# A change to a kernel

A Trainium2 kernel in raw Bass. Each change is traced through the code before it is run; then its result is given, and at the end why.

## The inputs

From the reference program:

~~~python
D_MODEL = 1024
BATCH = 1
SEQ = 512
DEPTH = 1
N_Q_HEADS = 8
N_KV_HEADS = 2
HEAD_DIM = 64
ATTN_WIDTH = N_Q_HEADS * HEAD_DIM
WINDOW = 128
BLOCK = 128
CONV_WIDTH = D_MODEL - ATTN_WIDTH
CONV_K = 3
QKV_COLS = (N_Q_HEADS + 2 * N_KV_HEADS) * HEAD_DIM
IN_COLS = QKV_COLS + 3 * CONV_WIDTH
N_EXPERTS = 32
TOP_K = 4
D_FF = D_MODEL
SWIGLU_ALPHA = 1.702
SWIGLU_LIMIT = 7.0
MOE_BLOCK = 128
EPS = 1e-5
kernel_name = "hymba_conv_swa_sink_alibi_moe"
_drawn_inputs = setup_inputs
def setup_inputs(seed: int = 0) -> dict:
    key = jax.random.key(seed)
    ks = jax.random.split(key, 16)
    f32 = jnp.float32
    nrm = lambda k, shape, scale: jax.random.normal(k, shape, f32) * scale
    return {
        'x': nrm(ks[0], (BATCH, SEQ, D_MODEL), 1.0),
        'g_mix': 1.0 + nrm(ks[1], (DEPTH, D_MODEL), 0.02),
        'w_in': nrm(ks[2], (DEPTH, D_MODEL, IN_COLS), D_MODEL ** -0.5),
        'conv_w': nrm(ks[3], (DEPTH, CONV_K, CONV_WIDTH), CONV_K ** -0.5),
        'sinks': nrm(ks[4], (DEPTH, N_Q_HEADS), 0.5),
        'g_attn_out': 1.0 + nrm(ks[5], (DEPTH, ATTN_WIDTH), 0.02),
        'g_conv_out': 1.0 + nrm(ks[6], (DEPTH, CONV_WIDTH), 0.02),
        'w_out': nrm(ks[7], (DEPTH, D_MODEL, D_MODEL), D_MODEL ** -0.5),
        'g_ffn': 1.0 + nrm(ks[8], (DEPTH, D_MODEL), 0.02),
        'w_router': nrm(ks[9], (DEPTH, D_MODEL, N_EXPERTS), D_MODEL ** -0.5),
        'b_router': nrm(ks[10], (DEPTH, N_EXPERTS), 0.01),
        'w1': nrm(ks[11], (DEPTH, N_EXPERTS, D_MODEL, 2 * D_FF), D_MODEL ** -0.5),
        'b1': nrm(ks[12], (DEPTH, N_EXPERTS, 2 * D_FF), 0.02),
        'w2': nrm(ks[13], (DEPTH, N_EXPERTS, D_FF, D_MODEL), D_FF ** -0.5),
        'b2': nrm(ks[14], (DEPTH, N_EXPERTS, D_MODEL), 0.02),
        'g_final': 1.0 + nrm(ks[15], (D_MODEL,), 0.02),
    }
def setup_inputs(seed=0):
    import zlib
    import numpy as np
    out = dict(_drawn_inputs(seed))
    spreads = {}
    factors = {'b1': 6.77, 'b2': 7.859, 'g_final': 2.865}
    for name, (base, spread) in spreads.items():
        noise = np.random.default_rng([zlib.crc32(name.encode()), seed]).standard_normal(out[name].shape)
        drawn = base * np.exp(spread * noise) if base else spread * noise
        out[name] = __import__('jax').numpy.asarray(drawn.astype(out[name].dtype))
    for name, factor in factors.items():
        out[name] = (out[name] * factor).astype(out[name].dtype)
    return out
~~~

## The kernel

This version passes the check below. Parts that the changes do not touch are left out, as marked.

~~~python
from contextlib import ExitStack
import concourse.bass as bass
from concourse import mybir
F32 = mybir.dt.float32
F32R = mybir.dt.float32r
BF16 = mybir.dt.bfloat16
I32 = mybir.dt.int32
U32 = mybir.dt.uint32
ALU = mybir.AluOpType
ACT = mybir.ActivationFunctionType
AX_X = mybir.AxisListType.X
P = 128
D = 1024
SEQ = 512
TB = SEQ // P
KT = D // P
HEADS, KV_HEADS, HD = 8, 2, 64
GRP = HEADS // KV_HEADS
AW = HEADS * HD
CW = D - AW
CT = CW // P
CONV_K = 3
QKV = (HEADS + 2 * KV_HEADS) * HD
CONV_COLS = 3 * CW
QKV_TILES = QKV // P
E = 32
TOPK = 4
FF = 1024
SLOT = 2 * FF
W2_SLOTS = 4
W2_K = KT // W2_SLOTS
PER = KT + W2_SLOTS
RING = 16
# ... lines 34 to 39 left out
ROWS = SEQ * TOPK
# ... lines 41 to 44 left out
KINDS = "BBSS" + "BBSBSBS" * 4
BIG = [kind == "B" for kind in KINDS]
N_BIG = sum(BIG)
# ... lines 48 to 54 stand in the diff
W_OUT_EARLY = tuple(k for k in range(KT) if k not in W_OUT_LATE)
W_OUT_PLACES = dict(zip(W_OUT_EARLY + W_OUT_LATE, (6, 7, 4, 5, 0, 1, 2, 3)))
def head_place(h):
    return (h % 2) * (HEADS // 2) + h // 2
def place_head(at):
    return (at % (HEADS // 2)) * 2 + at // (HEADS // 2)
def layer_kernel(nc, x, g_mix, w_in, conv_w, sinks, g_attn_out, g_conv_out, w_out,
                 g_ffn, w_router, b_router, w1, b1, w2, b2, g_final, out):
    ctx = ExitStack()
    with ctx:
        def sb(name, shape, dt=F32):
            return ctx.enter_context(nc.sbuf_tensor(name, shape, dt))
        def sb_r(name, shape, offset, dt=F32R):
            return nc.alloc_sbuf_tensor_at(name, shape, dt, offset=offset)
        def sem(name):
            return ctx.enter_context(nc.semaphore(name))
        h2_dram = nc.dram_tensor("h2_rows", (ROWS, D), F32).ap()
# ... lines 72 to 74 left out
        X = sb("X", [P, TB, D])
# ... lines 76 to 78 left out
        actT = sb_r("actT", [P, 6, P], nc.sbuf_base - D * 4, F32)
# ... lines 80 to 82 left out
        ring2 = sb("ring2", [P, W2_SLOTS * SLOT])
        ring2_r = sb_r("ring2_r", [P, W2_SLOTS * SLOT], nc.sbuf_base - W2_SLOTS * SLOT * 4)
        assert nc.sbuf_base - ring_at == PER * SLOT * 4
        ring_a = sb_r("ring_a", [P, PER, SLOT], ring_at, F32)
        xnT = sb("xnT", [P, KT, SEQ])
        xnT_hi = sb_r("xnT_hi", [P, KT, SEQ], nc.sbuf_base - KT * SEQ * 4)
# ... lines 89 to 95 stand in the diff
        mixer = sb("mixer", [P, 3 * SLOT])
        mixer_r = sb_r("mixer_r", [P, 3, SLOT], nc.sbuf_base - 3 * SLOT * 4)
        ring_b = sb_r("ring_b", [P, RING - PER, SLOT], nc.sbuf_base - 3 * SLOT * 4, F32)
        early = sb("early", [P, 4 * SEQ + CONV_K - 1])
        bias_split = sb("bias_split", [3 * E, 2 * FF + D], BF16)
        expert_sel = sb("expert_sel", [3 * E, E], BF16)
        bias_sel = sb("bias_sel", [3 * E, 2, P], BF16)
        ident = sb("ident", [P, P])
# ... lines 104 to 106 left out
        upto = sb("upto", [E, E], BF16)
# ... lines 108 to 130 left out
        ranks = sb("ranks", [P, TB, E])
        own_rank = sb("own_rank", [P, 2])
        tok_value = sb("tok_value", [P, TB, 2], BF16)
        tok_static = sb("tok_static", [P, 2], I32)
        where = sb("where", [P, 2 * E])
        row_f = sb("row_f", [P, TB, TOPK])
        first_row = sb("first_row", [P, TB])
        smaller = sb("smaller", [P, TB, TOPK, TOPK])
# ... lines 139 to 145 stand in the diff
        own_bonus = sb("own_bonus", [E, 1])
        place_rank = sb("place_rank", [E, E])
        expert_no = sb("expert_no", [E, 1], BF16)
# ... lines 149 to 157 left out
        ps = ctx.enter_context(nc.psum_tensor("ps", [P, 8, 512], F32))
# ... lines 159 to 161 left out
        def weight_tile(m):
            if m < QKV_TILES:
                c0 = (AW, 0, P, 2 * P, 3 * P, AW + P)[m]
                raw, low, at = w_qkv_sb, w_lo_qkv, KT * QKV + (m % 2) * KT * P
            else:
                n, part = (m - QKV_TILES) // 3, (m - QKV_TILES) % 3
                c0 = (1, 2, 0)[part] * CW + n * P
                raw, low, at = w_conv_sb, w_lo_conv, ((n % 2) * 3 + part) * KT * P
# ... lines 170 to 195 left out
        picked = upper[:, TB * TOPK * E:].rearrange("p (t k e) -> p t k e", t=TB, k=TOPK)
        gathered = scores[:, 0:HEADS // 2, :].rearrange("p h s -> p (h s)")
        gated_y = normed
        glu_c, lin_c, sig, act_v = (xnT[:, 2 * n:2 * n + 2, :].rearrange("p k t -> p (k t)") for n in range(4))
        def ring(r, n=1):
            return ring_a[:, r:r + n, :] if r < PER else ring_b[:, r - PER:r - PER + n, :]
# ... lines 202 to 205 left out
        B_GLU, B_BOTH, B_LIN, B_Y, B_T = 0, 1, 2, 4, 6
# ... lines 207 to 212 left out
        slot_in = [sem(f"slot_in{r}") for r in range(RING)]
        dve_step, act_step, pool_step = sem("dve_step"), sem("act_step"), sem("pool_step")
        consts_ready, alibi_ready, biases_ready = sem("consts_ready"), sem("alibi_ready"), sem("biases_ready")
# ... lines 216 to 235 left out
        counts_done, nb_ready, prefix_done, ovf_ready, ovf_in = sem("counts_done"), sem("nb_ready"), sem("prefix_done"), sem("ovf_ready"), sem("ovf_in")
        list_written, slots_in, tok_ready = sem("list_written"), sem("slots_in"), sem("tok_ready")
        slots_ready, sel_ready = sem("slots_ready"), sem("sel_ready")
# ... lines 239 to 245 stand in the diff
        w2_begun, y_ready = sem("w2_begun"), sem("y_ready")
        lines_ready, overflow_begun = sem("lines_ready"), sem("overflow_begun")
        y_out = [sem(f"y_out{b}") for b in range(2)]
        rows_ovf, y_ovf = sem("rows_ovf"), sem("y_ovf")
# ... lines 250 to 253 left out
        def w1_slot(i, k):
            return i * PER - W2_SLOTS + k if i else k
        def w2_slot(i, k):
            return (i + 1) * PER + W2_SLOTS + k if i < E - 1 else E * PER - W2_SLOTS + k
        arrived = {}
        landed = [0] * RING
        for i in range(E + 1):
            firsts = [(w1_slot(i, k), 2) for k in range(0, KT, 2)] if i < E else []
            firsts += [(w2_slot(i - 1, k), 1) for k in range(W2_SLOTS)] if i else []
            for n, width_n in firsts:
                landed[n % RING] += 16
                for m in range(n, n + width_n):
                    arrived[m] = slot_in[n % RING], landed[n % RING]
        assert sorted(arrived) == list(range(E * PER))
        def spare_slot(c):
# ... lines 269 to 274 stand in the diff
        def expert_blocks(run):
            for i in range(E):
# ... lines 277 to 288 left out
        def _(sp):
# ... lines 290 to 326 left out
            def load_w1(e, k, r):
                src = w1[0, e].rearrange("(s p j) n -> p s (j n)", p=P, j=2)
                sp.dma_start(ring(r, 2).rearrange("p j n -> p (j n)"), src[:, k // 2, :]).then_inc(slot_in[r], 16)
            def load_w2(e, k, r):
                src = w2[0, e].rearrange("(s p k) n -> p s (k n)", p=P, k=W2_K)
                sp.dma_start(ring(r)[:, 0, :], src[:, k, :]).then_inc(slot_in[r], 16)
            def wait_free(n):
                sp.wait_ge(slot_used, USES * (n - RING + 1))
            def load(i, _parity):
# ... lines 336 to 339 left out
                for k in range(0, KT, 2):
                    n = w1_slot(i, k)
                    if n == 0:
                        sp.wait_ge(part_done, 3 * CT)
# ... lines 344 to 350 stand in the diff
                if i == 0:
                    return
                for k in range(W2_SLOTS):
                    n = w2_slot(i - 1, k)
                    wait_free(n)
                    load_w2(ids[i - 1], k, n % RING)
# ... lines 357 to 367 left out
            with sp.If(n_ovf < 1):
                for k in range(TOPK - 1):
                    sp.wait_ge(slot_used, USES * (w1_slot(E - 1, KT - 1) + 1))
# ... lines 371 to 373 left out
            def load_overflow(o, i):
                e = sp.value_load(ovf_row[0:1, bass.ds(o * OVF_W, 1)], min_val=0, max_val=E - 1)
                sp.wait_ge(slot_used, (o + E) * (PER * USES))
# ... lines 377 to 392 left out
        def _(pe):
            mm = pe.matmul
# ... lines 395 to 399 left out
            pe.wait_ge(consts_ready, 1)
# ... lines 401 to 421 left out
            def scores_of(n, g):
                k0 = 0 if n else 1
# ... lines 424 to 431 left out
                for j in range(2):
                    for odd in range(2):
                        h, half = GRP * g + 2 * j + odd, odd * HD
# ... lines 435 to 448 left out
            def attend(n):
                k0 = 0 if n else 1
# ... lines 451 to 456 left out
                for g in range(KV_HEADS):
                    for kb in range(k0, 2):
                        for odd in range(2):
                            at = odd * (HEADS // 2) + 2 * g
# ... lines 461 to 488 left out
            def out_proj(t, n):
# ... lines 490 to 498 left out
                for order, k in enumerate(W_OUT_EARLY + W_OUT_LATE):
                    if t == 0 and n == 0:
                        pe.wait_ge(wout_lo, order + 1)
                    half, c = k // CT, k % CT
                    bank = ps[:, 2 * n + half, :]
# ... lines 504 to 525 left out
            def router(t):
                pe.wait_ge(h2T_a, t + 1)
                pe.wait_ge(h2T_b, t + 1)
                if t == 0:
                    pe.wait_ge(small_in, 16 * 8)
                    pe.wait_ge(consts_ready, 3)
# ... lines 532 to 538 left out
            def rank(t):
                pe.wait_ge(chosen_ready, t + 1)
                if t == 0:
                    pe.wait_ge(consts_ready, 2)
# ... lines 543 to 570 left out
            mm(ps[0:E, 4, 0:1], chosen_cum[:, TB, :], ones_bf[:, 0:1], start=True, stop=True)
            mm(ps[0:E, 4, E:2 * E], ones_bf[:, 0:E], chosen_cum[:, TB, :], start=True, stop=True).then_inc(counts_done, 1)
            pe.wait_ge(sort_ready, 1)
            mm(ps[0:1, 5, 2 * E:3 * E], expert_no[:, :], in_place[:, :], start=True, stop=True)
            mm(ps[0:3 * E, 5, 3 * E:4 * E], ident_bf[:, :, :].rearrange("e s f -> e (s f)"), in_place[:, :], start=True, stop=True)
            mm(ps[:, 5, 4 * E:6 * E], ones_bf[0:E, :], diag[:, :, :].rearrange("e s f -> e (s f)"), start=True, stop=True).then_inc(order_done, 1)
# ... lines 577 to 607 stand in the diff
                           bias_split[:, at + half * 512:at + (half + 1) * 512], start=True, stop=False)
                for q in range(4 if big else 0):
# ... lines 610 to 629 stand in the diff
                       bias_split[:, 2 * FF + half * 512:2 * FF + (half + 1) * 512], start=True, stop=False).then_inc(w2_begun, 1 if big else 3)
                for q in range(4 if big else 0):
# ... lines 632 to 652 stand in the diff
                pe.wait_ge(cur_ready, i + 1)
# ... lines 654 to 660 stand in the diff
            def compute(i, parity):
                first_product(i, parity)
                if i == 1:
# ... lines 664 to 666 left out
                if i:
# ... lines 668 to 671 left out
                    second_product(i - 1, 1 - parity, B_Y)
                    turn_act_of(i)
            pe.wait_ge(biases_ready, 2)
            turn_block(0)
            expert_blocks(compute)
# ... lines 677 to 693 stand in the diff
        @block.vector
        def _(dve):
            v = nc.vector
            chain = [0]
            def then(ins):
                chain[0] += 1
                ins.then_inc(dve_step, 1)
                dve.wait_ge(dve_step, chain[0])
            def norm(src, dst, gain, std_col, r_col, done):
                then(v.reciprocal(stat[:, r_col:r_col + 1], stat[:, std_col:std_col + 1]))
                return v.scalar_tensor_tensor(out=dst, in0=src, scalar=stat[:, r_col:r_col + 1], in1=gain,
                                              op0=ALU.mult, op1=ALU.mult).then_inc(done, 1)
# ... lines 706 to 709 left out
            def low_xn(t):
                for b in range(2):
                    dve.wait_ge(xn_hi, 2 * t + b + 1)
                    half = slice(4 * b, 4 * b + 4)
                    v.tensor_tensor(xnT_lo[:, t, half, :], ps[:, 2 * (t % 2) + b, :].rearrange("p (k t) -> p k t", k=4),
                                    xnT_hi[:, half, t * P:(t + 1) * P].bitcast(F32), ALU.subtract).then_inc(xn_lo, 1)
# ... lines 716 to 726 left out
            def bias_rest(part):
                raw, at = bias_parts[part]
# ... lines 729 to 732 left out
            def bias_low(part):
                raw, at = bias_parts[part]
# ... lines 735 to 743 left out
            dve.sem_inc(proj_dve, 1)
# ... lines 745 to 761 left out
            def biased_scores(n, g):
# ... lines 763 to 770 left out
                else:
                    for odd in range(2):
                        at = slice(odd * GRP + 2 * g, odd * GRP + 2 * g + 2)
# ... lines 774 to 781 left out
            def low_mix(t):
                dve.wait_ge(mix_hi, t + 1)
                rows = slice(t * P, (t + 1) * P)
# ... lines 785 to 788 left out
            for n in range(TB):
                k0 = 0 if n else 1
# ... lines 791 to 860 left out
            def second_norm(t):
# ... lines 862 to 868 left out
                for j in range(2):
                    src, gain = (at.rearrange("p (s q j) -> p j s q", j=2, q=P)[:, j, :, :] for at in (X[:, t, :], gain_ffn[:, :]))
# ... lines 871 to 924 left out
            v.tensor_scalar(tok_static[:, :], ps[:, 5, 0:2], 16384.0, None, ALU.add).then_inc(tok_ready, 1)
            COUNT, KEY, RANK, PLACE, SMALL, MORE, BLOCKS = range(7)
            col = [sort_f[:, n:n + 1] for n in range(7)]
# ... lines 928 to 938 left out
            dve.sem_inc(sort_ready, 1)
# ... lines 940 to 945 left out
            v.tensor_copy(ovf_nb16[:, :], col[BLOCKS].to_broadcast([E, OVF_ROWS])).then_inc(nb_ready, 1)
# ... lines 947 to 951 left out
            dve.wait_ge(prefix_done, 1)
            then(v.tensor_copy(ovf_m[0:OVF_ROWS, 0:2, :].rearrange("p a e -> p (a e)"), ps[0:OVF_ROWS, 4, 6 * E:8 * E]))
# ... lines 954 to 959 stand in the diff
                then(v.tensor_reduce(row_f[:, :, :], picked[:, :, :, :], AX_X, ALU.add))
                then(v.tensor_copy(row_i[:, :, :], row_f[:, :, :]))
                then(v.tensor_tensor(picked[:, :, :, :].rearrange("p t k e -> p (t k) e"), onehot[:, :, :, :].rearrange("p t k e -> p (t k) e"),
                                     by_place.to_broadcast([P, TB * TOPK, E]), ALU.mult))
                then(v.tensor_reduce(row_f[:, :, :], picked[:, :, :, :], AX_X, ALU.add))
# ... lines 965 to 967 left out
                v.tensor_tensor(entry[:, :, :, 0:1].rearrange("p t k w -> p t (k w)"), row_f[:, :, :], first_row[:, :].unsqueeze(2).to_broadcast([P, TB, TOPK]),
                                ALU.add).then_inc(entries_ready, 1)
# ... lines 970 to 987 left out
            def clamped(i, big, used):
                dve.wait_ge(slot_used, used)
                v.tensor_scalar(width(glu_c, big), width(ps_glu, big), LIMIT, None, ALU.min).then_inc(glu_ready, 1)
# ... lines 991 to 994 left out
                v.tensor_scalar(lin_c[:, 0:512], ps[:, B_LIN, :], LIMIT, -LIMIT, ALU.min, ALU.max).then_inc(lin_ready, 1)
            def product(i, big):
                dve.wait_ge(glu_ready, i + 1)
                dve.wait_ge(lin_ready, i + 1)
                v.scalar_tensor_tensor(out=width(lin_c, big), in0=width(lin_c, big), scalar=1.0, in1=width(glu_c, big),
                                       op0=ALU.add, op1=ALU.mult).then_inc(prod_ready, 1)
            def activated(i, big):
                dve.wait_ge(prod_ready, i + 1)
                dve.wait_ge(sig_ready, i + 1)
                if not (isinstance(i, int) and i == 0):
                    dve.wait_ge(act_turned, i)
                turned, a_in, b_in = width(act_v, big), width(lin_c, big), width(sig, big)
                v.tensor_tensor(turned.rearrange("p (s k q) -> p s q k", k=W2_K, q=P), a_in.rearrange("p (s q k) -> p s q k", k=W2_K, q=P),
                                b_in.rearrange("p (s q k) -> p s q k", k=W2_K, q=P), ALU.mult).then_inc(actv_ready, 1)
# ... lines 1009 to 1047 left out
        def _(act):
            a = nc.scalar
            chain = [0]
            def then(ins):
                chain[0] += 1
                ins.then_inc(act_step, 1)
                act.wait_ge(act_step, chain[0])
# ... lines 1055 to 1089 left out
            def bias_middle(part):
                raw, at = bias_parts[part]
# ... lines 1092 to 1131 left out
            def high_mix(t):
                act.wait_ge(o_ready, t + 1)
                act.wait_ge(convT_ready, CT)
                rows = slice(t * P, (t + 1) * P)
                a.activation(mixT_hi[:, 0:CT, rows], attnT[:, :, rows], ACT.Copy)
                a.activation(mixT_hi[:, CT:KT, rows], convT[:, :, rows], ACT.Copy).then_inc(mix_hi, 1)
            for n in range(TB):
                k0 = 0 if n else 1
# ... lines 1140 to 1153 left out
                a.activation(c_gate, ps[:, 0, :], ACT.Copy).then_inc(c_ready, 1)
# ... lines 1155 to 1159 left out
                for at in (0, 2):
                    c = TURNS[at]
                    act.wait_ge(probs_turned, GRP * n + at + 1)
                    if at == 0 and n >= 1:
                        act.wait_ge(pv_done, 2 * n)
                    a.activation(probsT[:, 2 * c:2 * c + 2, k0:2, :],
                                 ps[:, 4, :].rearrange("p (h k t) -> p h k t", h=2, k=2)[:, :, k0:2, :], ACT.Copy).then_inc(pT_act, 1)
# ... lines 1167 to 1178 left out
            def turned_h2(t):
                act.wait_ge(h2_turned, t + 1)
                a.activation(xnT[:, 0:4, t * P:(t + 1) * P], ps[:, 4, :].rearrange("p (k t) -> p k t", k=4),
                             ACT.Copy).then_inc(h2T_a, 1)
# ... lines 1183 to 1187 left out
            for t in range(TB):
# ... lines 1189 to 1192 left out
                row_std(X[:, t, :], waste, D, H_SUM + t, H_STD + t, std2_ready)
                if t >= 1:
                    gate_exp(t - 1)
                act.wait_ge(h2_ready, 2 * (t + 1))
                act.dma_start(h2_copies[t, :, 0, :], normed[:, t % 2, :]).then_inc(h2_stored, 16)
# ... lines 1198 to 1214 stand in the diff
                    act.wait_ge(actv_ready, i)
                a.activation(width(sig, big), width(glu_c, big), ACT.Sigmoid, scale=ALPHA).then_inc(sig_ready, 1)
            def gated(big, parity, bank, gates):
                if big:
                    a.activation(gated_y[:, parity, 512:768], ps[:, bank + 1, 0:256], ACT.Copy, scale=gates[:, QUARTERS, 1:2].bitcast(F32))
                a.activation(gated_y[:, parity, 0:512], ps[:, bank, :], ACT.Copy, scale=gates[:, HALVES, 1:2].bitcast(F32)).then_inc(y_ready, 1)
            def result(i, parity, bank):
                act.wait_ge(slot_used, USES * (w2_slot(i, W2_SLOTS - 1) + 1))
                if i == 0:
# ... lines 1224 to 1230 stand in the diff
                if i:
                    turned_act(i - 1, BIG[i - 1])
                if i < E - 1:
                    turned_rows(i + 1, BIG[i + 1])
                sigmoid(i, BIG[i])
# ... lines 1236 to 1241 left out
            def overflow(o, i):
# ... lines 1243 to 1245 left out
                act.wait_ge(slot_used, (o + E + 1) * (PER * USES))
                act.wait_ge(slot_ready, o + 1)
# ... lines 1248 to 1251 left out
            for t in range(TB):
# ... lines 1253 to 1255 left out
                a.activation(stat[:, F_STD + t:F_STD + t + 1], stat[:, F_SUM + t:F_SUM + t + 1], ACT.Sqrt, scale=1.0 / D, bias=eps_col[:, :]).then_inc(fstd_ready, 1)
        @block.gpsimd
        def _(pool):
            g = nc.gpsimd
            chain = [0]
            def then(ins):
                chain[0] += 1
                ins.then_inc(pool_step, 1)
                pool.wait_ge(pool_step, chain[0])
# ... lines 1265 to 1276 left out
            pool.sem_inc(consts_ready, 1)
# ... lines 1278 to 1285 left out
            pool.sem_inc(alibi_ready, 1)
# ... lines 1287 to 1318 left out
            pool.sem_inc(consts_ready, 1)
            def select(parity, place):
                g.tensor_copy(bias_sel[:, parity, :], expert_sel[:, place].to_broadcast([3 * E, P])).then_inc(cur_ready, 1)
            for b in range(2):
                select(b, slice(b, b + 1))
            pool.wait_ge(probs_turned, GRP * TB)
# ... lines 1325 to 1342 stand in the diff
                                     bounds_check=last_half_row, oob_is_err=False).then_inc(y_out[parity], 16)
                if BIG[i]:
                    g.indirect_dma_start(y_quarters, bass.IndirectOffsetOnAxis(slots[:, QUARTERS, i, 0:1], 0), gated_y[:, parity, 512:768], None,
                                         bounds_check=last_quarter_row, oob_is_err=False).then_inc(y_out[parity], 16)
# ... lines 1347 to 1350 left out
            pool.wait_ge(rows_turned, 1)
# ... lines 1352 to 1354 left out
            for t in range(TB):
                for k in range(TOPK):
                    g.indirect_dma_start(list_dram, bass.IndirectOffsetOnAxis(row_i[:, t, k:k + 1], 0), entry[:, t, k, :], None,
# ... lines 1358 to 1369 stand in the diff
                if i >= 2:
                    scatter(i - 2, parity)
# ... lines 1372 to 1383 stand in the diff
                if i == 4:
                    pool.wait_ge(ovf_ready, 2)
# ... lines 1386 to 1392 left out
                pool.wait_ge(y_out[b], scatters(b, E - 1))
            def overflow(o, i):
# ... lines 1395 to 1406 stand in the diff
                    g.tensor_scalar(lines, lines, factor, col[:, :], ALU.mult, ALU.add).then_inc(lines_ready, 1)
# ... lines 1408 to 1415 stand in the diff
                                     bounds_check=last_half_row, oob_is_err=False).then_inc(y_ovf, 16)
                g.indirect_dma_start(y_quarters, bass.IndirectOffsetOnAxis(cur_slot[:, QUARTERS, 0:1], 0), gated_y[:, 0, 512:768], None,
                                     bounds_check=last_quarter_row, oob_is_err=False).then_inc(y_ovf, 16)
                pool.wait_ge(y_ovf, (o + 1) * 32)
            overflow_blocks(pool, overflow_count(pool), overflow)
            pool.sem_inc(all_scattered, 1)
# ... lines 1422 to 1438 left out
~~~

## The check

Each version is built for the chip and then run in the instruction-level simulator with its race detector on. The run must end, and the outputs must be finite and agree with the reference within bounds. A version can fail by a data race, a semaphore race, a deadlock, NaN or inf, wrong values, a read of memory that it has not written, or a refusal by the build. The simulator fills memory that was never written with NaN and refuses most reads of bytes that still belong to an earlier tile.

## Change 1, to the kernel above

~~~diff
--- before.py
+++ after.py
@@ -48,7 +48,9 @@
 HALF = P // 2
 QUARTER = P // 4
 MANY = HALF + QUARTER
-LINES, HALVES, QUARTERS = range(3)
+HALVES, QUARTERS = range(2)
+GROUP = 4
+STATIC = 2
 OVF_W = 4
 TURNS = (0, 2, 1, 3)
 W_OUT_LATE = (3, 4, 5)
@@ -89,7 +91,8 @@
         normed = sb("normed", [P, 2, D])
         scores = sb("scores", [P, HEADS, 2 * P])
         probsT = sb("probsT", [P, HEADS, 2, P])
-        blockT = sb_r("blockT", [P, KT, MANY], nc.sbuf_base - HEADS * 2 * P * 4, F32)
+        rowsT = sb_r("rowsT", [P, KT, MANY], nc.sbuf_base - HEADS * 2 * P * 4, F32)
+        blockT = sb_r("blockT", [P, 6, P], nc.sbuf_base - HEADS * 2 * P * 4, F32)
         iota_r = sb_r("iota_r", [P, P], nc.sbuf_base - KT * P * 4, F32)
         ones_row = sb_r("ones_row", [1, P], nc.sbuf_base - P * 4, F32)
         pick = sb_r("pick", [P, 2, TB, P], nc.sbuf_base - KT * P * 4 + P * 4, BF16)
@@ -139,7 +142,7 @@
         row_i = sb("row_i", [P, TB, TOPK], I32)
         entry = sb("entry", [P, TB, TOPK, 2], I32)
         slots = sb("slots", [P, LIST_BLOCKS + 1, E, 2], I32)
-        cur_slot = sb("cur_slot", [P, 3, 2], I32)
+        cur_slot = sb("cur_slot", [P, 2, 2], I32)
         half_col = sb("half_col", [P, 1])
         quarter_col = sb("quarter_col", [P, 1])
         key_bonus = sb("key_bonus", [E, E])
@@ -239,7 +242,7 @@
         cur_copied, cur_ready = sem("cur_copied"), sem("cur_ready")
         rows_in, rows_cleared = sem("rows_in"), sem("rows_cleared")
         rows_turned, rows_ready = sem("rows_turned"), sem("rows_ready")
-        slot_used, slot_ready, lists_in = sem("slot_used"), sem("slot_ready"), sem("lists_in")
+        slot_used, slot_ready = sem("slot_used"), sem("slot_ready")
         glu_ready, lin_ready, sig_ready = sem("glu_ready"), sem("lin_ready"), sem("sig_ready")
         prod_ready, actv_ready, act_turned = sem("prod_ready"), sem("actv_ready"), sem("act_turned")
         actT_ready = sem("actT_ready")
@@ -269,6 +272,8 @@
             return c - c % 2 if c < KT else c
         def bigs(i):
             return sum(BIG[:i])
+        def fetches(upto):
+            return 16 * sum(2 if BIG[i] and i >= STATIC else 1 for i in range(upto + 1))
         def scatters(parity, upto):
             return 16 * sum(1 + BIG[i] for i in range(parity, upto + 1, 2))
         block = ctx.enter_context(nc.Block())
@@ -344,7 +349,7 @@
                     elif n == KT // 2:
                         sp.wait_ge(oproj_done, 2 * TB)
                     elif n == KT:
-                        sp.wait_ge(rows_in, 16)
+                        sp.wait_ge(rows_in, fetches(0))
                     elif n >= RING:
                         wait_free(n + 1)
                     load_w1(ids[i], k, n % RING)
@@ -577,31 +582,37 @@
             pe.wait_ge(nb_ready, 1)
             mm(ps[0:OVF_ROWS, 4, 6 * E:7 * E], ovf_nb16[:, :], upto[:, :], start=True, stop=True)
             mm(ps[0:OVF_ROWS, 4, 7 * E:8 * E], ovf_nb16[:, :], ident_bf[:, 0, :], start=True, stop=True).then_inc(prefix_done, 1)
-            def turn_x(big):
-                rows = MANY if big else HALF
+            def turn_lines():
                 for k in range(KT):
-                    ins = pe.transpose(ps[:, B_T + k // 4, k % 4 * MANY:k % 4 * MANY + rows],
-                                       gathered[0:rows, k * P:(k + 1) * P], ident[0:rows, 0:rows])
+                    ins = pe.transpose(ps[:, B_T + k // 4, k % 4 * MANY:(k % 4 + 1) * MANY],
+                                       gathered[0:MANY, k * P:(k + 1) * P], ident[0:MANY, 0:MANY])
                 ins.then_inc(rows_turned, 1)
-            def turn_act(big):
+            def turn(src, big, done):
                 for c in range(6 if big else 4):
-                    ins = pe.transpose(ps[:, B_T + c // 4, c % 4 * P:(c % 4 + 1) * P], act_v[:, c * P:(c + 1) * P], ident[:, :])
-                ins.then_inc(act_turned, 1)
+                    ins = pe.transpose(ps[:, B_T + c // 4, c % 4 * P:(c % 4 + 1) * P], src[:, c * P:(c + 1) * P], ident[:, :])
+                ins.then_inc(done, 1)
+            def x_of_lines(k):
+                return rowsT[:, k, 0:HALF], rowsT[:, k, HALF:MANY]
+            def x_of_parts(k):
+                return blockT[:, k % 4, k // 4 * HALF:(k // 4 + 1) * HALF], blockT[:, 4 + k % 2, k // 2 * QUARTER:(k // 2 + 1) * QUARTER]
             def turn_block(i):
-                pe.wait_ge(rows_in, i * 16 + 16)
+                pe.wait_ge(rows_in, fetches(i))
                 if i == 1:
                     pe.wait_ge(rows_ready, 2)
                 elif i:
                     pe.wait_ge(actT_ready, 2 * (i - 1))
-                turn_x(BIG[i])
+                if i < STATIC:
+                    turn_lines()
+                else:
+                    turn(gathered, BIG[i], rows_turned)
             def turn_act_of(i):
                 pe.wait_ge(actv_ready, i + 1)
                 if i == E - 1:
                     pe.wait_ge(actT_ready, 2 * i)
                 else:
                     pe.wait_ge(rows_ready, 2 * (i + 2))
-                turn_act(BIG[i])
-            def w1_product(big, parity, slot):
+                turn(act_v, BIG[i], act_turned)
+            def w1_product(big, parity, slot, x_of):
                 for b, at in ((B_GLU, 0), (B_LIN, FF)):
                     for half in range(2):
                         mm(ps[half * HALF:(half + 1) * HALF, b, :], bias_sel[:, parity, half * HALF:(half + 1) * HALF],
@@ -610,20 +621,21 @@
                     mm(ps[q * QUARTER:(q + 1) * QUARTER, B_BOTH, :], bias_sel[:, parity, q * QUARTER:(q + 1) * QUARTER],
                        bias_split[:, 0:2 * FF].rearrange("p (g n) -> p g n", g=2)[:, :, q * 256:(q + 1) * 256],
                        start=True, stop=False, tile_position=(0, q * QUARTER))
-                for k in range(KT):
-                    r, done, value = slot(k)
-                    pe.wait_ge(done, value)
-                    w, last = ring(r)[:, 0, :], k == KT - 1
-                    for b, at in ((B_GLU, 0), (B_LIN, FF)):
-                        for half in range(2):
-                            ins = mm(ps[half * HALF:(half + 1) * HALF, b, :], blockT[:, k, 0:HALF], w[:, at + half * 512:at + (half + 1) * 512],
-                                     start=False, stop=last)
-                            if b == B_LIN:
-                                ins.then_inc(slot_used, 1 if big else 3)
-                    for q in range(4 if big else 0):
-                        mm(ps[q * QUARTER:(q + 1) * QUARTER, B_BOTH, :], blockT[:, k, HALF:MANY],
-                           w.rearrange("p (g n) -> p g n", g=2)[:, :, q * 256:(q + 1) * 256], start=False, stop=last,
-                           tile_position=(0, q * QUARTER)).then_inc(slot_used, 1)
+                for k0 in range(0, KT, GROUP):
+                    for k in range(k0, k0 + GROUP):
+                        r, done, value = slot(k)
+                        pe.wait_ge(done, value)
+                        for b, at in ((B_GLU, 0), (B_LIN, FF)):
+                            for half in range(2):
+                                ins = mm(ps[half * HALF:(half + 1) * HALF, b, :], x_of(k)[0], ring(r)[:, 0, at + half * 512:at + (half + 1) * 512],
+                                         start=False, stop=(k == KT - 1))
+                                if b == B_LIN:
+                                    ins.then_inc(slot_used, 1 if big else 3)
+                    for k in range(k0, k0 + GROUP if big else k0):
+                        w = ring(slot(k)[0])[:, 0, :].rearrange("p (g n) -> p g n", g=2)
+                        for q in range(4):
+                            mm(ps[q * QUARTER:(q + 1) * QUARTER, B_BOTH, :], x_of(k)[1], w[:, :, q * 256:(q + 1) * 256],
+                               start=False, stop=(k == KT - 1), tile_position=(0, q * QUARTER)).then_inc(slot_used, 1)
             def w2_product(big, parity, slot, bank):
                 for half in range(2):
                     mm(ps[half * HALF:(half + 1) * HALF, bank, :], bias_sel[:, parity, half * HALF:(half + 1) * HALF],
@@ -632,21 +644,23 @@
                     mm(ps[q * QUARTER:(q + 1) * QUARTER, bank + 1, 0:256], bias_sel[:, parity, q * QUARTER:(q + 1) * QUARTER],
                        bias_split[:, 2 * FF + q * 256:2 * FF + (q + 1) * 256], start=True, stop=False,
                        tile_position=(0, q * QUARTER)).then_inc(w2_begun, 1)
-                for s in range(W2_SLOTS):
-                    r, done, value = slot(s)
-                    pe.wait_ge(done, value)
-                    w = ring(r)[:, 0, :]
-                    for j in range(W2_K):
-                        free, last = j == W2_K - 1, s == W2_SLOTS - 1 and j == W2_K - 1
+                steps = [(s, j) for s in range(W2_SLOTS) for j in range(W2_K)]
+                for at in range(0, len(steps), GROUP):
+                    for s, j in steps[at:at + GROUP]:
+                        r, done, value = slot(s)
+                        if j == 0:
+                            pe.wait_ge(done, value)
                         for half in range(2):
                             ins = mm(ps[half * HALF:(half + 1) * HALF, bank, :], actT[:, s % 2 * W2_K + j, s // 2 * HALF:(s // 2 + 1) * HALF],
-                                     w[:, j * D + half * 512:j * D + (half + 1) * 512], start=False, stop=last)
-                            if free:
+                                     ring(r)[:, 0, j * D + half * 512:j * D + (half + 1) * 512], start=False, stop=((s, j) == steps[-1]))
+                            if j == W2_K - 1:
                                 ins.then_inc(slot_used, 1 if big else 3)
-                        for q in range(4 if big else 0):
+                    for s, j in steps[at:at + GROUP if big else at]:
+                        for q in range(4):
                             ins = mm(ps[q * QUARTER:(q + 1) * QUARTER, bank + 1, 0:256], actT[:, 4 + j, s * QUARTER:(s + 1) * QUARTER],
-                                     w[:, j * D + q * 256:j * D + (q + 1) * 256], start=False, stop=last, tile_position=(0, q * QUARTER))
-                            if free:
+                                     ring(slot(s)[0])[:, 0, j * D + q * 256:j * D + (q + 1) * 256], start=False, stop=((s, j) == steps[-1]),
+                                     tile_position=(0, q * QUARTER))
+                            if j == W2_K - 1:
                                 ins.then_inc(slot_used, 1)
             def first_product(i, parity):
                 pe.wait_ge(rows_ready, 2 * (i + 1))
@@ -654,7 +668,8 @@
                 if i:
                     pe.wait_ge(glu_ready, i)
                     pe.wait_ge(lin_ready, i)
-                w1_product(BIG[i], parity, lambda k: (w1_slot(i, k) % RING, *arrived[w1_slot(i, k)]))
+                w1_product(BIG[i], parity, lambda k: (w1_slot(i, k) % RING, *arrived[w1_slot(i, k)]),
+                           x_of_lines if i < STATIC else x_of_parts)
             def second_product(i, parity, bank):
                 pe.wait_ge(actT_ready, 2 * (i + 1))
                 w2_product(BIG[i], parity, lambda k: (w2_slot(i, k) % RING, *arrived[w2_slot(i, k)]), bank)
@@ -677,17 +692,17 @@
             pe.wait_ge(lin_ready, E)
             second_product(E - 1, 1, B_GLU)
             def overflow(o, i):
-                pe.wait_ge(rows_ovf, (o + 1) * 16)
+                pe.wait_ge(rows_ovf, (o + 1) * 32)
                 pe.wait_ge(y_ready, i)
                 pe.wait_ge(actT_ready, i * 2)
-                turn_x(True)
+                turn(gathered, True, rows_turned)
                 pe.wait_ge(rows_ready, i * 2 + 2)
                 pe.wait_ge(cur_ready, i + 1)
                 def slot(c):
                     return c, slot_in[spare_slot(c)], (o + 1) * 16 + landed[spare_slot(c)]
-                w1_product(True, 0, slot)
+                w1_product(True, 0, slot, x_of_parts)
                 pe.wait_ge(actv_ready, i + 1)
-                turn_act(True)
+                turn(act_v, True, act_turned)
                 pe.wait_ge(actT_ready, i * 2 + 2)
                 w2_product(True, 0, lambda k: slot(KT + k), B_Y)
             overflow_blocks(pe, overflow_count(pe), overflow)
@@ -954,6 +969,20 @@
             dve.sem_inc(ovf_ready, 1)
             def list_entries():
                 by_place = where[:, 0:E].unsqueeze(1)
+                eighths, quarters, moved, moved_q = (picked.rearrange("p t k e -> p (t k e)")[:, n * TB * E:(n + 1) * TB * E].rearrange("p (t e) -> p t e", t=TB) for n in range(4))
+                then(v.tensor_copy(moved.bitcast(I32), ranks[:, :, :]))
+                v.tensor_scalar(eighths.bitcast(I32), moved.bitcast(I32), 3, None, ALU.logical_shift_right)
+                then(v.tensor_scalar(quarters.bitcast(I32), moved.bitcast(I32), 2, None, ALU.logical_shift_right))
+                v.tensor_copy(moved, eighths.bitcast(I32))
+                then(v.tensor_copy(moved_q, quarters.bitcast(I32)))
+                v.scalar_tensor_tensor(out=eighths, in0=moved, scalar=-9.0, in1=ranks[:, :, :], op0=ALU.mult, op1=ALU.add)
+                then(v.tensor_scalar(quarters, ranks[:, :, :], 7.0, float(HALF - 16), ALU.mult, ALU.add))
+                v.scalar_tensor_tensor(out=moved, in0=ranks[:, :, :], scalar=float(HALF), in1=eighths, op0=ALU.is_lt, op1=ALU.mult)
+                then(v.scalar_tensor_tensor(out=moved_q, in0=moved_q, scalar=-31.0, in1=quarters, op0=ALU.mult, op1=ALU.add))
+                then(v.scalar_tensor_tensor(out=eighths, in0=ranks[:, :, :], scalar=float(HALF), in1=moved_q, op0=ALU.is_ge, op1=ALU.mult))
+                then(v.scalar_tensor_tensor(out=quarters, in0=ranks[:, :, :], scalar=float(MANY), in1=eighths, op0=ALU.is_lt, op1=ALU.mult))
+                then(v.scalar_tensor_tensor(out=moved, in0=moved, scalar=7.0, in1=ranks[:, :, :], op0=ALU.mult, op1=ALU.add))
+                then(v.tensor_tensor(ranks[:, :, :], moved, quarters, ALU.add))
                 then(v.scalar_tensor_tensor(out=ranks[:, :, :], in0=ranks[:, :, :], scalar=float(E), in1=by_place.to_broadcast([P, TB, E]),
                                             op0=ALU.mult, op1=ALU.add))
                 then(v.tensor_tensor(picked[:, :, :, :], onehot[:, :, :, :], ranks[:, :, :].unsqueeze(2).to_broadcast([P, TB, TOPK, E]), ALU.mult))
@@ -1198,17 +1227,20 @@
                 act.dma_start(h2_copies[t, :, 1:TOPK, :], normed[:, t % 2, :].unsqueeze(1).to_broadcast([P, TOPK - 1, D])).then_inc(h2_copied, 16)
             turned_h2(TB - 1)
             gate_exp(TB - 1)
+            def turned(out, big, done):
+                a.activation(out[:, 0:4, :], ps[:, B_T, :].rearrange("p (c t) -> p c t", c=4), ACT.Copy).then_inc(done, 1 if big else 2)
+                if big:
+                    a.activation(out[:, 4:6, :], ps[:, B_T + 1, 0:2 * P].rearrange("p (c t) -> p c t", c=2), ACT.Copy).then_inc(done, 1)
             def turned_rows(i, big):
                 act.wait_ge(rows_turned, i + 1)
-                rows = MANY if big else HALF
-                for b in range(2):
-                    a.activation(blockT[:, 4 * b:4 * b + 4, 0:rows], ps[:, B_T + b, 0:4 * MANY].rearrange("p (k t) -> p k t", k=4)[:, :, 0:rows],
-                                 ACT.Copy).then_inc(rows_ready, 1)
+                if isinstance(i, int) and i < STATIC:
+                    for b in range(2):
+                        a.activation(rowsT[:, 4 * b:4 * b + 4, :], ps[:, B_T + b, 0:4 * MANY].rearrange("p (k t) -> p k t", k=4), ACT.Copy).then_inc(rows_ready, 1)
+                else:
+                    turned(blockT, big, rows_ready)
             def turned_act(i, big):
                 act.wait_ge(act_turned, i + 1)
-                a.activation(actT[:, 0:4, :], ps[:, B_T, :].rearrange("p (c t) -> p c t", c=4), ACT.Copy).then_inc(actT_ready, 1 if big else 2)
-                if big:
-                    a.activation(actT[:, 4:6, :], ps[:, B_T + 1, 0:2 * P].rearrange("p (c t) -> p c t", c=2), ACT.Copy).then_inc(actT_ready, 1)
+                turned(actT, big, actT_ready)
             def sigmoid(i, big):
                 act.wait_ge(glu_ready, i + 1)
                 if not (isinstance(i, int) and i == 0):
@@ -1224,7 +1256,7 @@
                     act.wait_ge(slots_ready, 1)
                 elif i >= 2:
                     act.wait_ge(y_out[parity], scatters(parity, i - 2))
-                gated(BIG[i], parity, bank, slots[:, 0:3, i, :])
+                gated(BIG[i], parity, bank, slots[:, 0:2, i, :])
             def evacuate(i, parity):
                 if i >= 2:
                     result(i - 2, parity, B_Y)
@@ -1325,18 +1357,29 @@
             g.memset(gathered, 0.0).then_inc(rows_cleared, 1)
             pool.wait_ge(pv_done, 2 * TB)
             g.memset(ones_row[:, :], 1.0)
-            g.iota(iota_r[:, :], [[1, P]], base=-1024, channel_multiplier=0, allow_small_or_imprecise_dtypes=True).then_inc(consts_ready, 1)
+            g.iota(iota_r[:, MANY:P], [[1, P - MANY]], base=MANY - 1024, channel_multiplier=0, allow_small_or_imprecise_dtypes=True)
+            g.iota(iota_r[:, HALF:MANY].rearrange("p (a b) -> p a b", b=8), [[1, 4], [4, 8]], base=HALF - 1024, channel_multiplier=0, allow_small_or_imprecise_dtypes=True)
+            g.iota(iota_r[:, 0:HALF].rearrange("p (a b) -> p a b", b=8), [[1, 8], [8, 8]], base=-1024, channel_multiplier=0, allow_small_or_imprecise_dtypes=True).then_inc(consts_ready, 1)
             last_row = pool.to_reg(ROWS - 1)
             last_half_row = pool.to_reg(2 * ROWS - 1)
             last_quarter_row = pool.to_reg(4 * ROWS - 1)
+            h2_halves = h2_dram.rearrange("t (h n) -> (t h) n", h=2)
+            h2_quarters = h2_dram.rearrange("t (h n) -> (t h) n", h=4)
             y_halves = y_dram.rearrange("t (h n) -> (t h) n", h=2)
             y_quarters = y_dram.rearrange("t (h n) -> (t h) n", h=4)
             list_rows = list_dram.rearrange("(r e) w -> r (e w)", e=E)
+            def fetch_parts(lists, big, done):
+                g.indirect_dma_start(gathered[:, 0:512], None, h2_halves, bass.IndirectOffsetOnAxis(lists[:, HALVES, 0:1], 0),
+                                     bounds_check=last_half_row, oob_is_err=False).then_inc(done, 16)
+                if big:
+                    g.indirect_dma_start(gathered[:, 512:768], None, h2_quarters, bass.IndirectOffsetOnAxis(lists[:, QUARTERS, 0:1], 0),
+                                         bounds_check=last_quarter_row, oob_is_err=False).then_inc(done, 16)
             def fetch(i):
-                rows = MANY if BIG[i] else HALF
-                at = tok_static[0:rows, i:i + 1] if i < 2 else slots[0:rows, LINES, i, 0:1]
-                g.indirect_dma_start(gathered[0:rows, :], None, h2_dram, bass.IndirectOffsetOnAxis(at, 0),
-                                     bounds_check=last_row, oob_is_err=False).then_inc(rows_in, 16)
+                if i < STATIC:
+                    g.indirect_dma_start(gathered[0:MANY, :], None, h2_dram, bass.IndirectOffsetOnAxis(tok_static[0:MANY, i:i + 1], 0),
+                                         bounds_check=last_row, oob_is_err=False).then_inc(rows_in, 16)
+                else:
+                    fetch_parts(slots[:, 0:2, i, :], BIG[i], rows_in)
             def scatter(i, parity):
                 pool.wait_ge(y_ready, i + 1)
                 g.indirect_dma_start(y_halves, bass.IndirectOffsetOnAxis(slots[:, HALVES, i, 0:1], 0), gated_y[:, parity, 0:512], None,
@@ -1358,12 +1401,15 @@
                                          bounds_check=LIST_RANKS * E - 1, oob_is_err=False).then_inc(list_written, 16)
             pool.wait_ge(list_written, 16 * (1 + TB * TOPK))
             in_sbuf = slots[:, :, :, :].rearrange("p b e w -> p b (e w)")
-            g.dma_start(in_sbuf[0:MANY, LINES, :], list_rows[0:MANY, :]).then_inc(lists_in, 16)
             for h in range(2):
                 g.dma_start(in_sbuf[h * HALF:(h + 1) * HALF, HALVES, :], list_rows[0:HALF, :]).then_inc(slots_in, 16)
             for q in range(4):
                 g.dma_start(in_sbuf[q * QUARTER:(q + 1) * QUARTER, QUARTERS, :], list_rows[HALF:MANY, :]).then_inc(slots_in, 16)
-            pool.wait_ge(lists_in, 16)
+            pool.wait_ge(slots_in, 16 * 6)
+            for which, factor, col in ((HALVES, 2.0, half_col), (QUARTERS, 4.0, quarter_col)):
+                lines = slots[:, which, :, 0:1]
+                then(g.tensor_scalar(lines, lines, factor, col[:, :], ALU.mult, ALU.add))
+            pool.sem_inc(slots_ready, 1)
             pool.wait_ge(sel_ready, 1)
             pool.wait_ge(h2_copied, 16 * TB)
             def move(i, parity):
@@ -1372,12 +1418,6 @@
                 if i < E - 2:
                     pool.wait_ge(rows_turned, i + 2)
                     fetch(i + 2)
-                if i == 0:
-                    pool.wait_ge(slots_in, 16 * 6)
-                    for which, factor, col in ((HALVES, 2.0, half_col), (QUARTERS, 4.0, quarter_col)):
-                        lines = slots[:, which, :, 0:1]
-                        then(g.tensor_scalar(lines, lines, factor, col[:, :], ALU.mult, ALU.add))
-                    pool.sem_inc(slots_ready, 1)
                 if 0 < i < E - 1:
                     pool.wait_ge(w2_begun, USES * i)
                     select(1 - parity, slice(i + 1, i + 2))
@@ -1395,12 +1435,11 @@
                 base = pool.value_load(ovf_row[0:1, bass.ds(o * OVF_W + 1, 1)], min_val=0, max_val=LIST_RANKS - MANY)
                 place = pool.value_load(ovf_row[0:1, bass.ds(o * OVF_W + 3, 1)], min_val=0, max_val=E - 1)
                 own = list_dram.rearrange("(r e) w -> r e w", e=E)[:, bass.ds(place, 1), :].rearrange("r e w -> r (e w)")
-                g.dma_start(cur_slot[0:MANY, LINES, :], own[bass.ds(base, MANY), :]).then_inc(cur_copied, 16)
                 for h in range(2):
                     g.dma_start(cur_slot[h * HALF:(h + 1) * HALF, HALVES, :], own[bass.ds(base, HALF), :]).then_inc(cur_copied, 16)
                 for q in range(4):
                     g.dma_start(cur_slot[q * QUARTER:(q + 1) * QUARTER, QUARTERS, :], own[bass.ds(base + HALF, QUARTER), :]).then_inc(cur_copied, 16)
-                pool.wait_ge(cur_copied, (o + 1) * (16 * 7))
+                pool.wait_ge(cur_copied, (o + 1) * (16 * 6))
                 pool.sem_inc(overflow_begun, 1)
                 for which, factor, col in ((HALVES, 2.0, half_col), (QUARTERS, 4.0, quarter_col)):
                     lines = cur_slot[:, which, 0:1]
@@ -1408,8 +1447,7 @@
                 pool.wait_ge(lines_ready, (o + 1) * 2)
                 select(0, bass.ds(place, 1))
                 pool.sem_inc(slot_ready, 1)
-                g.indirect_dma_start(gathered[0:MANY, :], None, h2_dram, bass.IndirectOffsetOnAxis(cur_slot[0:MANY, LINES, 0:1], 0),
-                                     bounds_check=last_row, oob_is_err=False).then_inc(rows_ovf, 16)
+                fetch_parts(cur_slot, True, rows_ovf)
                 pool.wait_ge(y_ready, i + 1)
                 pool.sem_inc(overflow_begun, 1)
                 g.indirect_dma_start(y_halves, bass.IndirectOffsetOnAxis(cur_slot[:, HALVES, 0:1], 0), gated_y[:, 0, 0:512], None,
~~~

### Trace

1. The hunks, in order.
 - Constants: `LINES` goes, `HALVES, QUARTERS` become 0 and 1; `GROUP = 4` and `STATIC = 2` are new.
 - SBUF: `rowsT` [P,8,96] and `blockT` [P,6,128] at the same offset inside `probsT`; `cur_slot` shrinks to [P,2,2].
 - Semaphores: `lists_in` goes. `fetches(upto)` is new; SP's gate for n == KT uses it.
 - PE: `turn_lines`, `turn`, `x_of_lines`, `x_of_parts`; `w1_product` and `w2_product` are reordered in groups of four (banks B_GLU, B_LIN, B_BOTH, B_Y, ring slots, `slot_used`).
 - PE overflow: `rowsT` path replaced by parts, `rows_ovf` counts 32 each.
 - DVE: a permutation of `ranks` with four scratch views of `picked`.
 - ACT: `turned`, `turned_rows`, `turned_act`, gates `slots[:, 0:2, ...]`.
 - Pool: permuted `iota_r`, half and quarter row fetches, `slots` line numbers formed before the moves, overflow lists 6 instead of 7.

2. SBUF views. `rowsT` is 8*96*4 = 3072 bytes, `blockT` 6*128*4 = 3072 bytes. Both start 8192 bytes before the end of `probsT`; `iota_r` starts 4096 before it. The ranges do not meet. No allocation grows.

3. Does the parts layout pick the right columns? Partition h*64+s of `gathered[:, 0:512]` holds half h of row s. Transposed chunk c gives columns h*512 + c*128, so k = 4h + c, and `blockT[:, k % 4, k // 4 * HALF:...]` is that: k=0 is chunk 0, columns 0:64; k=5 is chunk 1, columns 64:128; k=7 is chunk 3. For quarters, k = 2q + c: k=7 is chunk 5, columns 96:128. Both match `x_of_parts`.

4. Do the list positions agree with the static order? Column 8a+b of `iota_r[:, 0:64]` holds a+8b-1024, so rank r stands at 8(r%8)+r//8 = 8r-63(r//8). On DVE: `eighths` = r-9(r>>3), times 7, plus r, gives 8r-63(r>>3). Rank 13: 104-63 = 41, and column 41 (a=5, b=1) holds 13. In 64..95, column 64+8a+b holds 64+a+4b; the shift is 7q-31(q//4) with q = r-64, which is 7r+48-31(r>>2). `float(HALF - 16)` is 48. Rank 95: 665+48-713 = 0, and column 95 (a=3, b=7) holds 64+3+28 = 95. Ranks of 96 and more are unmoved. The maps agree, and the permutations stay inside 0..63 and 64..95, so the block limits hold.

5. Are the new DVE instructions ordered? Each unwaited one, such as `v.tensor_copy(moved, eighths.bitcast(I32))`, is followed by a `then` before any use of its result. The Trainium skill states that VectorE's queue is strict FIFO, and the `then` wait supplies the completion that a same-engine read needs. `picked` has four pieces of TB*E = 128 columns, 512 in all. Its storage `upper` has its definition left out; later lines already write the whole of `picked`.

6. `rows_in`: fetches(0) = 16, fetches(1) = 32. KINDS begins BBSS, so fetches(2) = 48, fetches(3) = 64, and block 4 (B) gives 96. `move(i)` issues fetch(i+2) only after `rows_turned` reaches i+2, so each total counts only fetches already due. The halves fetch names all 128 partitions and columns 0:512, the quarters fetch 512:768. Skipped rows leave values from `g.memset(gathered, 0.0)` or earlier fetches, all finite.

7. `slots`: six loads fill HALVES and QUARTERS in 128 partitions; `pool.wait_ge(slots_in, 16 * 6)` precedes the two waited `tensor_scalar`, and these precede fetch(2). ACT still waits on `slots_ready`. `half_col` and `quarter_col` have their writers left out.

8. Banks 6 and 7: `rows_ready` and `actT_ready` rise by 2 per block in every branch: 1+1 when big, 2 when small, 1+1 in the static form. `turn_block(i)` waits for `2 * (i - 1)` act copies and `turn_act_of(i)` for `2 * (i + 2)` row copies, so each transpose follows the copy that empties those banks. `blockT` for block i+1 is written only after its transposes, which follow first_product(i) on PE.

9. Ring slots under the new order. A slot is freed by `sp.wait_ge(slot_used, USES * (n - RING + 1))`, unchanged: it counts uses in slot order. A small block adds 3 on each of two matmuls per slot, a big one 2 plus 4, so USES is 6 (its line is left out; these increments imply it). Does a count of 6 still mean slot 0 is finished?
 Block 0 is big, `w1_slot(0, k)` = k. The first loop of the group runs the halves for k = 0, 1, 2, 3. Each k adds 2 from B_LIN:
 - after k=0: 2; after k=1: 4; after k=2: 6; after k=3: 8.
 Only then come the B_BOTH matmuls, which read `ring(slot(k)[0])`: k=0 takes the count 8 to 12, k=1 to 16, k=2 to 20, k=3 to 24.
 So 6 is reached by the last B_LIN matmul of k=2, before any of the four B_BOTH matmuls that read ring slot 0.

10. Who waits for that 6? `w2_slot(0, 0)` = 12+4 = 16, and 16 % 16 = 0. In load(1), after the w1 loads 8 to 15, `wait_free(16)` waits for 6 and `load_w2` writes `ring(0)`. Slot 16 has no other printed gate: the `rows_in` and `oproj_done` waits apply to earlier w1 loads and concern no w1 product. The DMA may therefore write ring slot 0 while PE still has `w[:, :, q * 256:(q + 1) * 256]` of that slot to read. The load 17 is alike: it waits for 12, reached when k=0's quarters end, while k=1's four quarter matmuls still read slot 1. Load 18 waits for 18, reached half-way through k=2's quarter start, with reads of slot 2 outstanding. Load 19 waits for 24, and this alone is right.

11. Could another order cover the reads? The B_BOTH matmuls follow the sixth increment on PE, and no later increment is needed by SP for slot 16. The PE's in-order matmuls put those reads after the increment, which is the wrong side. A DMA's start-up delay, about 2 µs by the Trainium skill's page on DMA, makes actual overlap uncertain but is not a synchronisation. The accesses are unordered.

12. The same occurs in `w2_product`: W2_K is 2, so a group covers two slots. The halves add 2+2 = 4, then the j=1 quarters of the first slot add 4. Its count of 6 arrives after two of those four quarters, with two reads left. Middle and last big blocks repeat it; group ends restore the count. Small blocks have no quarter matmuls and stay right.

13. Other places: the overflow's `rows_ovf` rises 32 per block and is waited as `(o + 1) * 32`; six `cur_copied` loads match 16*6. Accumulation groups still start with the bias matmul and end at k = 7 or the last step.

14. The layouts, permutations and counts close. The ring release does not: quarter-tile reads were moved behind increments that let SP refill the same slots, at the first big block and on every schedule an unordered pair. A deadlock is not indicated, because totals per group are unchanged and a group covers at most four of the ring's sixteen slots. The forecast is a data race on the weight ring, first between `load_w2` into ring slot 0 and block 0's B_BOTH matmuls.

Verdict before the run: it fails with a data race (chance of passing: 8 in 100).

### Result

The version failed with a data race.

~~~text
RaceCondition: Single-core race (core 0)
WRITE(ring_a_53) without proper synchronization with prior op READ(ring_a_53) which is PE instruction #915, but this WRITE is only synchronized with PE instructions through #910. The current op is SDMA packets on HWDGE queue of SP (qSPDynamicHW) engines 0,1,2,3,4,5,6,7,8,9,10,11,12,13,14,15 (#54 on engine 0).
Prior Instruction I-3048 :  PE Matmult out=[dt.float32@ps_set+512:[[4096, 32], [1, 512]]] in=[dt.float32@ring_a_53_set:[[24576, 128], [1024, 2], [1, 256]], dt.float32@rowsT_55_set+64:[[768, 128], [1, 32]]] start_tensor_calc=False stop_tensor_calc=False tile_size=(128, 32) tile_position=(0, 0)  update:S[slot_used]++1
Current Instruction I-129 :  SP DMACopy wait:S[slot_used]>=6 out=[dt.float32@ring_a_53_set:[[24576, 128], [1, 2048]]] in=[dt.float32@in_w2_set:[[2048, 128], [1, 2048]]] queue=qSPDynamicHW mode=Copy oob_is_err=True cce_op=AluOpType.bypass single_packet=False ant_dge_precooked=True  update:S[slot_in0]+=16
~~~

## Trying a fix

Steps 9 and 10 found this; step 12 has its twin. PE #915 is a `B_BOTH` read at `rowsT` +64; `wait:S[slot_used]>=6` covers PE only through #910. On big blocks the release must end on each slot's last quarter matmul, in both products.

~~~diff
--- before.py
+++ after.py
@@ -630,11 +630,11 @@
                                 ins = mm(ps[half * HALF:(half + 1) * HALF, b, :], x_of(k)[0], ring(r)[:, 0, at + half * 512:at + (half + 1) * 512],
                                          start=False, stop=(k == KT - 1))
-                                if b == B_LIN:
-                                    ins.then_inc(slot_used, 1 if big else 3)
+                                if b == B_LIN and not big:
+                                    ins.then_inc(slot_used, 3)
                     for k in range(k0, k0 + GROUP if big else k0):
                         w = ring(slot(k)[0])[:, 0, :].rearrange("p (g n) -> p g n", g=2)
                         for q in range(4):
                             mm(ps[q * QUARTER:(q + 1) * QUARTER, B_BOTH, :], x_of(k)[1], w[:, :, q * 256:(q + 1) * 256],
-                               start=False, stop=(k == KT - 1), tile_position=(0, q * QUARTER)).then_inc(slot_used, 1)
+                               start=False, stop=(k == KT - 1), tile_position=(0, q * QUARTER)).then_inc(slot_used, 3 if q == 3 else 1)
             def w2_product(big, parity, slot, bank):
                 for half in range(2):
@@ -654,6 +654,6 @@
                             ins = mm(ps[half * HALF:(half + 1) * HALF, bank, :], actT[:, s % 2 * W2_K + j, s // 2 * HALF:(s // 2 + 1) * HALF],
                                      ring(r)[:, 0, j * D + half * 512:j * D + (half + 1) * 512], start=False, stop=((s, j) == steps[-1]))
-                            if j == W2_K - 1:
-                                ins.then_inc(slot_used, 1 if big else 3)
+                            if j == W2_K - 1 and not big:
+                                ins.then_inc(slot_used, 3)
                     for s, j in steps[at:at + GROUP if big else at]:
                         for q in range(4):
@@ -662,5 +662,5 @@
                                      tile_position=(0, q * QUARTER))
                             if j == W2_K - 1:
-                                ins.then_inc(slot_used, 1)
+                                ins.then_inc(slot_used, 3 if q == 3 else 1)
             def first_product(i, parity):
                 pe.wait_ge(rows_ready, 2 * (i + 1))
~~~

Each slot of a big block now adds 1+1+1+3 on its quarters, and each multiple of 6 is reached only after that slot's last read. Block totals stay. PE needs at most four slots before a release, and each load waits for a slot sixteen earlier, so no deadlock appears. The remaining risk is an intermediate threshold in a left-out line, or a hidden fault in the permutation or fetches; both look less likely than a pass. Chance of passing: 86 in 100.

The patched version passed the check.

The run confirms the `w1_product` cure; the patched version was not run on a chip. The regrouping stays; against change 1, only counts that came before a slot's last read are given up. "must end ... in both products" is too strong: no load waited on an early `w2_product` count, and no run tested those two hunks alone. "each load waits for a slot sixteen earlier" is false for the first sixteen slots and the overflow loads.

## Why change 1 failed

The rule, from the code and the message: the count that a load waits for must not be reached before the last read of the slot it refills, unless another wait orders the load after that read. In the passing kernel the four quarter matmuls of k came right after its halves, so the sixth increment was the slot's last read. A chip is exposed too: the skill page says engines run unsynchronised, and only a semaphore orders them. Whether the write lands early is a matter of timing.

The trace in hindsight. Steps 9 and 10 decided it. The message confirms the inferred USES.

False: step 1, "`rowsT` path replaced by parts": the old overflow used `turn_x` and `blockT`; `rowsT` is new.

False: step 12, "The same occurs in `w2_product`". The slot's own count of 6 is early, as the step says, but no load waits for it. For blocks 0 to 28, `w2_slot(i, k) + 16` is `w1_slot(i + 3, k)`, loaded in pairs behind `wait_free(n + 1)`. That asks for 12 within the group, which the group's last quarter matmul gives. Block 29 is small. Block 30 is the last big; its w2 slots are 376 to 379, whose successors start at 392, above 383, and the overflow load waits for at least 32*72 = 2304, the main loop's whole count. The w1 slots of later big blocks do repeat the reported fault.

False: step 11, "A DMA's start-up delay, about 2 µs". That figure is the whole fixed cost of a DMA and is mostly completion latency; a DMA issued from SP reaches its first byte after about 0.6 µs. The step's conclusion does not need the figure.

Step 8's "follow first_product(i)" rests on left-out calls of `turn_block`. The patched version shows no fault in the layouts under this check.

To carry over. When matmuls that read a ring slot are regrouped, recount at each wait value which read supplies the increment that frees the slot: a total that is unchanged per group does not keep a count tied to the slot's last reader.
